# A change to a kernel

A Trainium2 kernel in raw Bass. Each change is traced through the code before it is run; then its result is given, and at the end why.

## The inputs

From the reference program:

~~~python
D_MODEL = 1024
BATCH = 1
SEQ = 512
DEPTH = 1
MIX_WIDTH = D_MODEL
ATTN_WIDTH = D_MODEL // 2
HGRN_WIDTH = MIX_WIDTH - ATTN_WIDTH
DIFF_HEADS = 4
DIFF_VDIM = ATTN_WIDTH // DIFF_HEADS
DIFF_QK = DIFF_VDIM // 2
Q_BLOCK = 128
HGRN_HEADS = 4
HGRN_DIM = HGRN_WIDTH // HGRN_HEADS
HGRN_CHUNK = 64
PEER_HEADS = 8
N_KEYS = 128
N_EXPERTS = N_KEYS * N_KEYS
PEER_TOPK = 16
PEER_QDIM = 256
PEER_QHALF = PEER_QDIM // 2
PEER_TOKEN_BLOCK = 128
N_MOD = 6
EPS = 1e-6
SPLIT_SIZES = [DIFF_HEADS * 2 * DIFF_QK, DIFF_HEADS * 2 * DIFF_QK, ATTN_WIDTH,
               HGRN_WIDTH, HGRN_WIDTH, HGRN_WIDTH, HGRN_WIDTH]
IN_COLS = sum(SPLIT_SIZES)
SPLIT_POINTS = [int(v) for v in np.cumsum(SPLIT_SIZES)[:-1]]
kernel_name = "hybrid_diffattn_hgrn2_peer_block"
_drawn_inputs = setup_inputs
def setup_inputs(seed: int = 0) -> dict:
    key = jax.random.key(seed)
    ks = jax.random.split(key, 20)
    f32 = jnp.float32
    D = D_MODEL
    nrm = lambda k, shp, s: jax.random.normal(k, shp, f32) * s
    gain = lambda k, shp: 1.0 + 0.02 * jax.random.normal(k, shp, f32)
    return {
        "x": nrm(ks[0], (BATCH, SEQ, D), 1.0),
        "c": nrm(ks[1], (BATCH, D), 1.0),
        "w_ada": nrm(ks[2], (DEPTH, D, N_MOD * D), 0.5 * D ** -0.5),
        "b_ada": nrm(ks[3], (DEPTH, N_MOD * D), 0.02),
        "g_pre_mix": gain(ks[4], (DEPTH, D)),
        "g_post_mix": gain(ks[5], (DEPTH, D)),
        "g_pre_ffn": gain(ks[6], (DEPTH, D)),
        "g_post_ffn": gain(ks[7], (DEPTH, D)),
        "w_in": nrm(ks[8], (DEPTH, D, IN_COLS), D ** -0.5),
        "lam_qk": nrm(ks[9], (DEPTH, 4, DIFF_QK), 0.1),
        "g_diff_sub": gain(ks[10], (DEPTH, DIFF_VDIM)),
        "lb_theta": nrm(ks[11], (DEPTH + 1, HGRN_WIDTH), 0.1),
        "g_hgrn_out": gain(ks[12], (DEPTH, HGRN_DIM)),
        "w_out": nrm(ks[13], (DEPTH, MIX_WIDTH, D), MIX_WIDTH ** -0.5),
        "w_pq": nrm(ks[14], (DEPTH, D, PEER_HEADS * PEER_QDIM), D ** -0.5),
        "sub_keys": nrm(ks[15], (DEPTH, PEER_HEADS, 2, N_KEYS, PEER_QHALF), PEER_QHALF ** -0.5),
        "expert_u": nrm(ks[16], (DEPTH, N_EXPERTS, D), D ** -0.5),
        "expert_v": nrm(ks[17], (DEPTH, N_EXPERTS, D), D ** -0.5),
    }
def setup_inputs(seed=0):
    import zlib
    import numpy as np
    out = dict(_drawn_inputs(seed))
    spreads = {}
    factors = {'g_post_ffn': 8.0, 'lam_qk': 3.484, 'lb_theta': 4.566, 'g_hgrn_out': 3.08}
    for name, (base, spread) in spreads.items():
        noise = np.random.default_rng([zlib.crc32(name.encode()), seed]).standard_normal(out[name].shape)
        drawn = base * np.exp(spread * noise) if base else spread * noise
        out[name] = __import__('jax').numpy.asarray(drawn.astype(out[name].dtype))
    for name, factor in factors.items():
        out[name] = (out[name] * factor).astype(out[name].dtype)
    return out
~~~

## The kernel

This version passes the check below. Parts that the changes do not touch are left out, as marked.

~~~python
from contextlib import ExitStack
import concourse.bass as bass
from concourse import mybir
F32 = mybir.dt.float32
F32R = mybir.dt.float32r
BF16 = mybir.dt.bfloat16
U32 = mybir.dt.uint32
ALU = mybir.AluOpType
ACT = mybir.ActivationFunctionType
AX_X = mybir.AxisListType.X
P = 128
D = 1024
S = 512
TT = S // P
KC = D // P
# ... lines 16 to 19 left out
PH = 8
TOPK = 16
NKEY = 128
# ... lines 23 to 27 left out
RAW = 4
SPLIT = (2, 4)
UNIT = 1024
JG = 4
GROUPS = NKEY // JG
TB = 32
DT = TT - 1
LONE = TT - DT
SD = DT * P
SO = LONE * P
NTB = SD // TB
SLOTS = PH * TOPK
FETCH = DT + RAW - 1
CHUNK_K = 16
KEPT = 28
# ... lines 43 to 45 left out
        self.sem = sem
# ... lines 47 to 51 left out
class LoopSteps:
    def __init__(self, sem, i, each):
        self.sem, self.i, self.each = sem, i, each
# ... lines 55 to 59 left out
    def done(self):
        assert self.n == self.each, self.n
class Memory:
    pass
def build(nc, a):
    with ExitStack() as outer:
        m = Memory()
        def sb(name, shape, dt=F32, stack=outer):
            return stack.enter_context(nc.sbuf_tensor(name, shape, dt))
        def sem(name):
            return outer.enter_context(nc.semaphore(name))
        m.sb, m.sem = sb, sem
# ... lines 72 to 85 left out
        m.rowg = sb("rowg", [P, 2, D])
# ... lines 87 to 89 left out
        m.gsub = sb("sub_gains", [P, 2])
        m.unit_landed = [sem(f"unit_landed{i}") for i in range(RAW)]
        m.unit_hi = sem("unit_hi")
        m.unit_lo = sem("unit_lo")
        m.unit_used = sem("unit_used")
        m.unit_evac = sem("unit_evac")
        m.units = 0
        m.evacs = 0
        stage_project(nc, a, m)
        stage_mix(nc, a, m)
        m.actT = sb("actT", [P, 2, KC, S], F32R)
        m.split = SPLIT[1]
# ... lines 102 to 108 stand in the diff
        m.iota_bf = m.room[:, at + NKEY:at + NKEY + NKEY * ROUND // 2].bitcast(BF16).rearrange("p (k t) -> p k t", t=ROUND)
        m.iota_end = at + NKEY + NKEY * ROUND // 2
        m.raw = m.sb("raw3", [P, RAW, UNIT])
        m.hl = m.sb("hl3", [P, 2, SPLIT[1], UNIT], F32R)
        stage_join(nc, a, m)
        stage_select(nc, a, m)
        m.v_raw = m.sb("v_raw", [P, JG, D])
        m.v_landed = [sem(f"v_landed{j}") for j in range(JG)]
        m.stored = [sem("stored0"), sem("stored1")]
        stage_gates(nc, a, m)
        m.gates_landed = [sem("gates_landed0"), sem("gates_landed1")]
        m.gates_in = m.sb("group_gates", [P, 2, NTB, JG, TB])
        m.acts_in = m.sb("acts_in", [P, JG, SD])
        m.kept = m.sb("kept_acts", [P, KEPT, S])
        stage_rest(nc, a, m)
        stage_experts(nc, a, m)
def units_load(nc, sp, m, src, raw, n0, count, after=None, done=0):
# ... lines 126 to 140 left out
def units_hi(nc, act, m, raw, hl, n0, count, done=0):
    def body(i, k, first):
        for u in range(done if first else 0, RAW):
# ... lines 144 to 146 left out
            nc.scalar.activation(hl[:, 0, u % m.split, :], raw[:, u, :], ACT.Copy).then_inc(m.unit_hi, 1)
# ... lines 148 to 151 left out
def unit_lo(nc, dve, m, raw, hl, u, n):
    dve.wait_ge(m.unit_hi, n + 1)
    nc.vector.tensor_tensor(hl[:, 1, u % m.split, :], raw[:, u, :], hl[:, 0, u % m.split, :].bitcast(F32),
                            ALU.subtract).then_inc(m.unit_lo, 1)
PASSES = ((0, 0), (0, 1), (1, 0))
def column_units_pe(nc, pe, m, hl, n0, e0, count, piece_lo=None):
# ... lines 158 to 199 left out
def row_units_dve(nc, dve, m, raw, hl, dst, n0, e0, groups, after=None, done=0, evac=None,
                  between=None):
# ... lines 202 to 271 left out
def split_act(nc, act, m, actT, banks, piece, transposed, bank_free, piece_lo, hi_ready, modulated, sh, between=None,
              turned=None):
    for dc in range(KC):
# ... lines 275 to 283 left out
        nc.scalar.activation(actT[:, 0, dc, :], piece[:, dc % 2, :], ACT.Copy).then_inc(hi_ready, 1)
def modulate(nc, m, out, x, modulated, sh, dc):
    if not modulated:
        return nc.scalar.activation(out, x, ACT.Copy)
    return nc.scalar.activation(out, x, ACT.Identity, scale=m.scale[:, dc:dc + 1], bias=m.mod[:, sh + dc:sh + dc + 1])
def split_dve(nc, dve, actT, piece, hi_ready, piece_lo, between=None):
    for dc in range(KC):
# ... lines 291 to 293 left out
        nc.vector.tensor_tensor(actT[:, 1, dc, :], piece[:, dc % 2, :], actT[:, 0, dc, :].bitcast(F32),
                                ALU.subtract).then_inc(piece_lo, 1)
def stage_project(nc, a, m):
# ... lines 297 to 311 left out
    with ExitStack() as own:
# ... lines 313 to 323 left out
        spare = m.projT[:, KC * S:]
# ... lines 325 to 342 left out
        def _(sp):
# ... lines 344 to 363 left out
            pair(PAIRS_FIRST[1], spare, m.ada_landed[3])
# ... lines 365 to 415 left out
        def _(act):
# ... lines 417 to 421 left out
            for t in range(TT):
                nc.scalar.activation(xn[:, t, :], x[:, t, :], ACT.Copy, scale=m.rstd[:, t:t + 1]).then_inc(xn_ready, 1)
            for dc in range(KC):
                act.wait_ge(transposed, dc + 1)
                nc.scalar.activation(xT[:, dc, :], m.psum[dc % 2][:], ACT.Copy).then_inc(bank_free, 1)
            for u in range(2):
                act.wait_ge(m.unit_landed[u], 16)
                nc.scalar.activation(hl[:, 0, u, :], raw[:, u, :], ACT.Copy).then_inc(m.unit_hi, 1)
            act.wait_ge(bank_free, KC)
            act.wait_ge(scale_ready, 1)
            for dc in range(KC):
# ... lines 433 to 437 left out
                nc.scalar.activation(m.actT[:, 0, dc, :], xT[:, dc, :], ACT.Copy).then_inc(hi_ready, 1)
# ... lines 439 to 453 left out
        def _(dve):
# ... lines 455 to 460 left out
            ada_dve(nc, dve, m, acc, spare, 1)
# ... lines 462 to 476 left out
            for dc in range(KC):
                dve.wait_ge(hi_ready, dc + 1)
                nc.vector.tensor_tensor(m.actT[:, 1, dc, :], xT[:, dc, :], m.actT[:, 0, dc, :].bitcast(F32),
                                        ALU.subtract).then_inc(piece_lo, 1)
# ... lines 481 to 493 left out
            nc.vector.tensor_tensor(theta[:, 0:HEADS], theta[:, 0:HEADS], theta[:, HEADS:2 * HEADS],
                                    ALU.subtract).then_inc(theta_diff, 1)
# ... lines 496 to 558 left out
def stage_mix(nc, a, m):
    with ExitStack() as own:
        def sb(name, shape, dt=F32):
            return m.sb(name, shape, dt, own)
# ... lines 563 to 622 left out
        def _(act):
# ... lines 624 to 626 left out
            for n in range(STEPS_A + LAST):
# ... lines 628 to 636 left out
                if n >= 3:
                    h, t = divmod(n - 3, TT)
                    act.wait_ge(attn_out, n - 2)
                    A(cat[:, t, h * HD:(h + 1) * HD], m.psum[5][:, 0:HD], ACT.Copy).then_inc(attn_read, 1)
                if 2 <= n < STEPS_A + 2:
# ... lines 642 to 645 left out
                    A(mixedT[:, n % 2, 0:k], m.psum[4][:, 0:k], ACT.Copy).then_inc(mixedT_ready, 1)
# ... lines 647 to 666 left out
                for i in KB_AT.get(n, ()):
                    act.wait_ge(kb_tr, i + 1)
                    A(kbT[:, i, :], m.psum[6 + i % 2][:], ACT.Copy).then_inc(kbT_ready, 1)
# ... lines 670 to 675 left out
            def scale_out(t):
                act.wait_ge(inverses, t + 1)
                for h in range(HEADS):
                    last = A(cat[:, t, (HEADS + h) * HD:(HEADS + h + 1) * HD], m.psum[t][:, h * HD:(h + 1) * HD],
                             ACT.Copy, scale=ss[:, 1, t, h:h + 1])
# ... lines 681 to 694 left out
        def _(dve):
# ... lines 696 to 702 left out
            m.dve.then(dve, V.tensor_tensor(lams[:, 0:1], lams[:, 3:4], lams[:, 2:3], ALU.subtract))
# ... lines 704 to 745 left out
            for n in range(STEPS_A + LAST):
# ... lines 747 to 771 left out
                if item is not None:
                    if item == 0:
# ... lines 774 to 776 left out
                        V.tensor_tensor(e, bv, ref, ALU.subtract).then_inc(diff_ready, 1)
                    elif item == "kb":
                        dve.wait_ge(f_ready, 2 * len(LEVELS))
                        e = E[:, 1, :].rearrange("p (n c) -> p n c", c=CHUNK)
                        V.tensor_tensor(e, last_b.to_broadcast([P, HEADS * NCH, CHUNK]), b_k, ALU.subtract
                                        ).then_inc(diff_ready, 1)
                    else:
# ... lines 784 to 788 left out
                        V.tensor_tensor(e, bv, ref, ALU.subtract).then_inc(diff_ready, 1)
# ... lines 790 to 913 left out
def stage_join(nc, a, m):
    h2T = m.actT
    with ExitStack() as own:
# ... lines 917 to 925 left out
        sem = m.sem
# ... lines 927 to 963 left out
        def _(act):
            A = nc.scalar.activation
            rounds = n0 // RAW
            def hi(n):
# ... lines 968 to 970 left out
                A(hl[:, 0, n % RAW, :], raw[:, n % RAW, :], ACT.Copy).then_inc(m.unit_hi, 1)
# ... lines 972 to 979 left out
            for dc in range(KC):
                act.wait_ge(cat_tr, dc + 1)
                A(catT[:, 0, dc, :], m.psum[dc % 4][:], ACT.Copy, scale=m.gsub[:, dc // HEADS:dc // HEADS + 1]
# ... lines 983 to 1003 left out
            for dc in range(KC):
# ... lines 1005 to 1012 left out
                A(h2T[:, 0, dc, :], piece[:, dc % 4, :], ACT.Copy).then_inc(hi_ready, 1)
# ... lines 1014 to 1016 left out
        def _(dve):
# ... lines 1018 to 1020 left out
            def times_gain(g, t):
                dve.wait_ge(squared, g * TT + t + 1)
                V.tensor_tensor(y[:, t, g * S:(g + 1) * S], m.psum[4 + t][:], m.rowg[:, 0, g * S:(g + 1) * S], ALU.mult
                                ).then_inc(m.unit_evac, 1)
            for dc in range(KC):
                dve.wait_ge(cat_hi, dc + 1)
                V.scalar_tensor_tensor(catT[:, 1, dc, :], m.psum[dc % 4][:], m.gsub[:, dc // HEADS:dc // HEADS + 1],
                                       catT[:, 0, dc, :].bitcast(F32), ALU.mult, ALU.subtract).then_inc(cat_lo, 1)
# ... lines 1029 to 1032 left out
            for c in range(4):
                dve.wait_ge(row_ready, c + 1)
                m.dve.then(dve, V.tensor_copy(m.rowg[:, c // 2, (c % 2) * S:(c % 2 + 1) * S], m.psum[c][:]))
# ... lines 1036 to 1066 left out
            for dc in range(KC):
                dve.wait_ge(hi_ready, dc + 1)
                V.tensor_tensor(h2T[:, 1, dc, :], piece[:, dc % 4, :], h2T[:, 0, dc, :].bitcast(F32), ALU.subtract
# ... lines 1070 to 1139 left out
PRE = GROUPS
# ... lines 1141 to 1153 left out
def stage_select(nc, a, m):
    with ExitStack() as own:
        def sb(name, shape, dt=F32):
            return m.sb(name, shape, dt, own)
        qT = sb("qT", [P, RAW, S])
        keys = sb("keys", [P, HJ * NKEY])
        raw, hl = m.raw, m.hl
        scores = sb("key_scores", [P, HJ, TT * NKEY])
        early = qT[:, 0:2, :]
        rest = sb("rest", [P, 2 * TT, NKEY])
# ... lines 1164 to 1173 left out
        n = 3 * DT * SLOTS
        slots = room[:, 0:n].rearrange("p (t w n) -> p t w n", t=DT, w=3)
        slots_u = room[:, n:n + 3 * TT * SLOTS].bitcast(U32).rearrange("p (w t n) -> p w t n", t=TT, w=3)
        chosen = room[:, TT * D - TT * SLOTS:].rearrange("p (t h k) -> p t h k", t=TT, h=PH)
        n = m.iota_end
        places = room[:, n:n + NCAND]
        token = room[:, n + NCAND:n + NCAND + LONE]
        n += NCAND + LONE
        total = room[:, n:n + TT * PH].rearrange("p (t h) -> p t h", t=TT)
        sem = m.sem
# ... lines 1184 to 1195 left out
        def _(sp):
            sp.dma_start(keys[:], a.keys).then_inc(keys_landed, 16)
            units_load(nc, sp, m, a.w_pq, raw, n0, HJ, done=RAW)
            def body(i, first):
                for u in range(RAW):
# ... lines 1201 to 1203 left out
                    if not (first and u < 2):
                        sp.wait_ge(m.unit_evac, i + (e0 + HJ + u - 1))
                        sp.dma_start(a.early[bass.ds(i + (u - 2), 1), :, :].rearrange("a p f -> p (a f)"),
                                     early[:, u % 2, :]).then_inc(early_stored[u % 2], 16)
# ... lines 1208 to 1213 left out
            for u in range(2):
                sp.wait_ge(m.unit_evac, e0 + HJ + early_units - 1 + u)
                sp.dma_start(a.early[early_units - 2 + u], early[:, u, :]).then_inc(early_stored[u], 16)
        @block.gpsimd
        def _(pool):
            g = nc.gpsimd
            for out, pattern, step in ((places, [[1, NCAND]], 0), (m.iota, [[1, NKEY]], 0),
                                       (m.iota_bf, [[1, NKEY], [0, ROUND]], 0), (token, [[P, LONE]], 1)):
                g.iota(out, pattern, base=SD if step else 0, channel_multiplier=step,
                       allow_small_or_imprecise_dtypes=True).then_inc(iota_ready, 1)
            def codes(k, b):
                pool.wait_ge(index_ready, k)
                g.tensor_copy(vf[:, b, 0], vi[:, b, 0:TT, :]).then_inc(places_ready, 1)
                g.tensor_scalar(vf[:, b, 1], vi[:, b, TT:, :], float(NKEY), None, ALU.mult).then_inc(places_ready, 1)
# ... lines 1228 to 1231 left out
            def low(n):
                u = n % RAW
                pool.wait_ge(m.unit_hi, n0 + n + 1)
                g.tensor_tensor(hl[:, 1, u, :], raw[:, u, :], hl[:, 0, u, :].bitcast(F32),
                                ALU.subtract).then_inc(m.unit_lo, 1)
# ... lines 1237 to 1242 left out
        def _(act):
            def hi(i, k, u):
                act.wait_ge(m.unit_landed[u], k * 16 + (n0 // RAW + 1) * 16)
                act.wait_ge(m.unit_used, i + (n0 - m.split + 1 + u))
                nc.scalar.activation(hl[:, 0, u % m.split, :], raw[:, u, :], ACT.Copy).then_inc(m.unit_hi, 1)
            def read_queries(i, u):
                act.wait_ge(m.unit_used, i + (n0 + u + 1))
                nc.scalar.activation(qT[:, u % RAW, :], m.psum[u % 2][:], ACT.Copy).then_inc(m.unit_evac, 1)
            def read_scores(i, u):
                act.wait_ge(scored, i + (u + 1))
                nc.scalar.activation(scores[:, bass.ds(i + u, 1), :].rearrange("p a n -> p (a n)"),
                                     m.psum[2 + u % RAW][:], ACT.Copy).then_inc(scores_read, 1)
# ... lines 1255 to 1265 left out
            def early_round(i, k, first):
                for u in range(RAW):
# ... lines 1268 to 1270 left out
                    elif not first or u >= 1:
# ... lines 1272 to 1274 left out
                        nc.scalar.activation(early[:, (u - 1) % 2, :], m.psum[(u - 1) % 2][:], ACT.Gelu
# ... lines 1276 to 1286 left out
            for t in range(DT):
                act.wait_ge(slots_tr, t + 1)
                nc.scalar.activation(m.slotsT[:, :, t * P:(t + 1) * P],
                                     m.psum[4 + t][:, 0:3 * P].rearrange("p (w n) -> p w n", w=3), ACT.Copy
# ... lines 1291 to 1293 left out
            nc.scalar.activation(early[:, 1, :], m.psum[1][:], ACT.Gelu).then_inc(m.unit_evac, 1)
            act.wait_ge(slots_read, DT)
        @block.vector
        def _(dve):
# ... lines 1298 to 1343 left out
            V.tensor_tensor(tops, tops, total.rearrange("p t h -> p (t h)").unsqueeze(2)
                            .to_broadcast([P, TT * PH, TOPK]), ALU.subtract).then_inc(shifted, 1)
# ... lines 1346 to 1348 left out
            for t in range(TT):
                to = slots[:, t, 2, :] if t < DT else m.own_gate[:, t - DT, :]
# ... lines 1351 to 1356 left out
            st.then(dve, V.tensor_scalar(slots_u[:, 0], slots_u[:, 2], NKEY - 1, None, ALU.bitwise_and))
# ... lines 1358 to 1360 left out
            for b in range(LONE):
# ... lines 1362 to 1364 left out
        def _(pe):
# ... lines 1366 to 1375 left out
            def score(i, u, first):
# ... lines 1377 to 1381 left out
                for t in range(TT):
                    last = nc.tensor.matmul(m.psum[2 + u % RAW][:, t * P:(t + 1) * P],
                                            qT[:, u % RAW, t * P:(t + 1) * P],
                                            keys[:, bass.ds((i + u) * NKEY, NKEY)], start=True, stop=True)
# ... lines 1386 to 1410 left out
    m.evacs += HJ + early_units
ROUND = 8
ACT_ROWS = 4
PER = 4
CHUNKS = ROUND // PER
GATE_PAIRS = SD // (2 * TB)
BUFS = 2
DROW = NKEY * SD + 1024
def stage_gates(nc, a, m):
    with ExitStack() as own:
        def sb(name, shape, dt=F32):
# ... lines 1422 to 1433 stand in the diff
        gated = sem("gated")
        gates_read = [sem("gates_read_by_act"), sem("gates_read_by_dve")]
        acts_stored = m.acts_stored = [sem(f"acts_stored{i}") for i in range(RAW)]
        stored = m.stored
        n0, e0 = m.units, m.evacs
        rounds = SD // ROUND
        count = rounds
        per_half = TB // ROUND
        pool_n = ROUND - ACT_ROWS
        block = own.enter_context(nc.Block())
        def chunk_bank(b, c):
            return m.psum[2 + CHUNKS * (b % BUFS) + c]
        @block.sync
        def _(sp):
            def store_acts(n):
                sp.wait_ge(m.unit_evac, e0 + n + 1)
                sp.dma_start(a.early[EARLY + n], acts[:, n % RAW, :]).then_inc(acts_stored[n % RAW], 16)
            def store_gates(q):
# ... lines 1452 to 1454 left out
                dst = a.gates[:, 0:NKEY * SD].rearrange("p (g n) -> p g n", n=NTB * JG * TB)
                sp.dma_start(dst[:, 0:GROUPS, q * JG * TB:(q + 1) * JG * TB],
                             gates[:, k, :, :].rearrange("p (g j) t -> p g (j t)", j=JG)).then_inc(stored[k], 16)
# ... lines 1458 to 1465 left out
        def _(pool):
            def body(i, first):
                for b in range(per_half):
                    pool.wait_ge(hits_ready, i * per_half + (b + 1))
                    if not (first and b < BUFS):
                        pool.wait_ge(gated, i * (per_half * CHUNKS) + (b + 1 - BUFS) * CHUNKS)
                    n = bass.ds(i * TB + b * ROUND, pool_n)
                    nc.gpsimd.tensor_tensor(
                        onehot1[:, b % BUFS, 0:pool_n, :].rearrange("p t k -> p k t"), hits[:, b % BUFS, :, 0:pool_n],
                        slotsT[:, 2, n].unsqueeze(1).to_broadcast([P, NKEY, pool_n]), ALU.mult
# ... lines 1476 to 1480 left out
        def _(act):
            A = nc.scalar.activation
            def hi(n):
                act.wait_ge(m.unit_landed[n % RAW], (n0 // RAW + n // RAW + 1) * 16)
                act.wait_ge(m.unit_used, n0 - m.split + 1 + n)
                A(hl[:, 0, n % m.split, :], raw[:, n % RAW, :], ACT.Copy).then_inc(m.unit_hi, 1)
            def gelu(n):
                act.wait_ge(m.unit_used, n0 + n + 1)
                if n >= RAW:
                    act.wait_ge(acts_stored[n % RAW], 16 * (n // RAW))
                A(acts[:, n % RAW, :], m.psum[n % 2][:], ACT.Gelu).then_inc(m.unit_evac, 1)
            def scale_rows(r):
                act.wait_ge(hits_ready, r + 1)
                if r >= BUFS:
                    act.wait_ge(gated, (r + 1 - BUFS) * CHUNKS)
                for u in range(pool_n, ROUND):
                    at = r * ROUND + u
                    last = A(onehot1[:, r % BUFS, u, :], hits[:, r % BUFS, :, u], ACT.Copy,
                             scale=slotsT[:, 2, at:at + 1])
                last.then_inc(act_rows, 1)
            def read_gates(r):
# ... lines 1502 to 1505 left out
                at = r % per_half * ROUND
                A(gates[:, k, :, at:at + PER], chunk_bank(r, 0)[:].rearrange("p (t j) -> p j t", t=PER), ACT.Copy
# ... lines 1508 to 1517 left out
        def _(dve):
            V = nc.vector
            m.dve.then(dve, V.tensor_copy(first_bf[:], slotsT[:, 0, :]))
            def low(n):
                dve.wait_ge(m.unit_hi, n0 + n + 1)
                V.tensor_tensor(hl[:, 1, n % m.split, :], raw[:, n % RAW, :], hl[:, 0, n % m.split, :].bitcast(F32),
                                ALU.subtract).then_inc(m.unit_lo, 1)
            def onehots(r):
                if r >= BUFS:
                    dve.wait_ge(gated, (r + 1 - BUFS) * CHUNKS)
                n = slice(r * ROUND, (r + 1) * ROUND)
                V.tensor_tensor(hits[:, r % BUFS], iota_bf,
                                first_bf[:, n].unsqueeze(1).to_broadcast([P, NKEY, ROUND]), ALU.is_equal
                                ).then_inc(hits_ready, 1)
                V.tensor_tensor(onehot2[:, r % BUFS], iota.unsqueeze(1).to_broadcast([P, ROUND, NKEY]),
                                slotsT[:, 1, n].unsqueeze(2).to_broadcast([P, ROUND, NKEY]), ALU.is_equal
                                ).then_inc(second_ready, 1)
            def read_second_half(r):
# ... lines 1536 to 1539 left out
                at = r % per_half * ROUND + PER
                V.tensor_copy(gates[:, k, :, at:at + PER], chunk_bank(r, 1)[:].rearrange("p (t j) -> p j t", t=PER)
# ... lines 1542 to 1549 left out
        def _(pe):
# ... lines 1551 to 1560 left out
            def round_(i, b, first):
                pe.wait_ge(pool_rows, i * per_half + (b + 1))
                pe.wait_ge(second_ready, i * per_half + (b + 1))
                for c in range(CHUNKS):
                    if not (first and b < BUFS):
                        pe.wait_ge(gates_read[c], i * per_half + (b - BUFS + 1))
                    if c == pool_n // PER:
                        pe.wait_ge(act_rows, i * per_half + (b + 1))
                    for k in range(PER):
                        u = c * PER + k
                        last = nc.tensor.matmul(chunk_bank(b, c)[:, k * NKEY:(k + 1) * NKEY],
                                                onehot1[:, b % BUFS, u, :], onehot2[:, b % BUFS, u, :],
                                                start=True, stop=True)
                    last.then_inc(gated, 1)
            def body(i, first):
                for n in range(per_half):
                    tile(i, n, first)
                    round_(i, n, first)
            body(0, True)
            with pe.Fori(1, rounds // per_half) as i:
                body(i, False)
            tile(count // per_half, 0, False)
# ... lines 1583 to 1588 stand in the diff
        sem = m.sem
        acts_stored, stored_before = m.acts_stored, SD // ROUND // RAW
        gates_landed = m.gates_landed
# ... lines 1592 to 1603 stand in the diff
        def _(sp):
            size = NTB * JG * TB
            def load_gates(g):
                if g >= 2:
                    sp.wait_ge(weighed, (g - 1) * JG)
                at = (first_group + g) * size
                sp.dma_start(gates[:, g % 2].rearrange("p b j t -> p (b j t)"), a.gates[:, at:at + size]
                             ).then_inc(gates_landed[g % 2], 16)
            def store(n):
                sp.wait_ge(weighed, n + 1)
                sp.dma_start(a.early[WEIGHED_FROM + n], kept[:, n % KEPT, :]).then_inc(acts_stored[n % RAW], 16)
            for k in range(2):
                sp.wait_ge(m.stored[k], 16 * GATE_PAIRS)
            for u in range(RAW):
                sp.wait_ge(acts_stored[u], 16 * stored_before)
            load_gates(0)
# ... lines 1620 to 1634 stand in the diff
            def hi(n):
                act.wait_ge(m.unit_landed[n % RAW], (n0 // RAW + n // RAW + 1) * 16)
                act.wait_ge(m.unit_used, n0 - m.split + 1 + n)
# ... lines 1638 to 1648 stand in the diff
            def hi_of_v(n):
                act.wait_ge(m.v_landed[n], 16)
                act.wait_ge(m.unit_used, n0 + count - RAW + n + 1)
                A(hl[:, 0, n, :], m.v_raw[:, n, :], ACT.Copy).then_inc(m.v_hi, 1)
            for n in range(count):
                if n + 2 < count:
# ... lines 1655 to 1665 stand in the diff
            def low(n):
                dve.wait_ge(m.unit_hi, n0 + n + 1)
                V.tensor_tensor(hl[:, 1, n % m.split, :], raw[:, n % RAW, :], hl[:, 0, n % m.split, :].bitcast(F32),
                                ALU.subtract).then_inc(m.unit_lo, 1)
            def weigh(n):
                g, j = divmod(n, JG)
                if j == 0:
                    dve.wait_ge(gates_landed[g % 2], (g // 2 + 1) * 16)
                dve.wait_ge(m.unit_evac, e0 + n + 1)
                part = kept[:, n % KEPT, 0:SD].rearrange("p (b t) -> p b t", t=TB)
                V.tensor_tensor(part, part, gates[:, g % 2, :, j, :], ALU.mult).then_inc(weighed, 1)
            def lo_of_v(n):
                dve.wait_ge(m.v_hi, n + 1)
                V.tensor_tensor(hl[:, 1, n, :], m.v_raw[:, n, :], hl[:, 0, n, :].bitcast(F32), ALU.subtract
                                ).then_inc(m.v_lo, 1)
# ... lines 1681 to 1693 stand in the diff
                for u in range(1 if first else 0, RAW):
                    pe.wait_ge(m.unit_lo, i + (n0 + 1 + u))
                    if not (first and u < 2):
                        pe.wait_ge(m.unit_evac, i + (e0 - 1 + u))
                    for kc in range(KC):
                        for j, (x, z) in enumerate(PASSES):
                            last = nc.tensor.matmul(m.psum[u % 2][:], hl[:, x, u % m.split, kc * P:(kc + 1) * P],
                                                    m.actT[:, z, kc, :], start=(kc == 0 and j == 0),
                                                    stop=(kc == KC - 1 and j == 2))
                    last.then_inc(m.unit_used, 1)
# ... lines 1704 to 1710 stand in the diff
    return m.psum[2 + half * DT + t]
def expert_tile(nc, pe, m, w, i, j, first, final, bank_done=None):
    pe.wait_ge(m.v_lo, i + (j + 1))
    pe.wait_ge(m.w_ready, i + (j + 1))
    places = [(t, half) for half in range(2) for t in range(DT)]
    if final:
        places.sort()
    for t, half in places:
        for k, (x, z) in enumerate(PASSES):
            last = nc.tensor.matmul(bank(m, t, half)[:], w[:, x, t * P:(t + 1) * P],
                                    m.hl[:, z, j, half * S:(half + 1) * S],
                                    start=(first and k == 0), stop=(final and k == 2))
        if final:
            last.then_inc(bank_done, 1)
    if not final:
        last.then_inc(m.v_used, 1)
def group_order():
    kinds = (("plain", 0, WEIGHED_FROM // JG), ("stored", WEIGHED_FROM // JG, (NKEY - KEPT) // JG),
             ("kept", (NKEY - KEPT) // JG, GROUPS))
    places = [((g - lo + 0.5 - 0.4 * (kind == "kept")) / (hi - lo), g, kind)
              for kind, lo, hi in kinds for g in range(lo, hi)]
    return [(g, kind) for _, g, kind in sorted(places)]
SEQUENCE = group_order()
TILES = [g * JG + j for g, _ in SEQUENCE for j in range(JG)]
def stage_experts(nc, a, m):
    with ExitStack() as own:
        def sb(name, shape, dt=F32):
            return m.sb(name, shape, dt, own)
        v_raw, v, gates, acts, kept = m.v_raw, m.hl, m.gates_in, m.acts_in, m.kept
        free = m.actT[:].rearrange("p a k s -> p (a k s)")
        w = free[:, 0:2 * JG * SD].rearrange("p (a j t) -> p a j t", a=2, j=JG)
# ... lines 1742 to 1756 stand in the diff
        fetch_landed = [sem(f"fetch_landed{i}") for i in range(FETCH)]
        act_landed = [sem("own_act_landed0"), sem("own_act_landed1")]
        fetch_read, own_weighed, own_added = sem("fetch_read"), sem("own_weighed"), sem("own_added")
        squares, roots, out_ready = sem("squares5"), sem("roots5"), sem("out_ready")
        part_ready, bank_done = sem("part_ready5"), sem("bank_done5")
        parts = sb("sumsq_parts5", [P, 2, TT])
        first_part = sb("first_part5", [P, TT])
        x2_landed, out_stored = sem("x2_landed"), sem("out_stored")
        tiles = NKEY
        chunks = SLOTS // CHUNK_K
        first_row = 8
        kinds = [kind for _, kind in SEQUENCE]
        plain_at = [n for n in range(NKEY) if kinds[n // JG] == "plain"]
        block = own.enter_context(nc.Block())
        def kind(n):
            return kinds[n // JG]
        def plain_before(n):
            return sum(JG for k in kinds[:n // JG] if k == "plain") + (n % JG if kind(n) == "plain" else 0)
        def loads_before(n):
            return sum(k != "kept" for k in kinds[:n // JG])
        def source(n):
            if kind(n) == "plain":
                return weighed[:, plain_before(n) % 3, :]
            if kind(n) == "stored":
                return acts[:, n % JG, :]
            return kept[:, (TILES[n] - WEIGHED_FROM) % KEPT, 0:SD]
        @block.sync
        def _(sp):
            size = NTB * JG * TB
            last_load = [None]
            def load_v(n):
                j = n % JG
                sp.wait_ge(v_lo, n - JG + 1)
                sp.dma_start(v_raw[:, j, :], a.v[TILES[n]]).then_inc(v_landed[j], 16)
            def load_acts(n):
                j = n % JG
                earlier = [i for i in range(n // JG) if kinds[i] != "kept"]
                if earlier:
                    sp.wait_ge(w_ready, earlier[-1] * JG + j + 1)
                if kind(n) == "stored":
                    r = TILES[n] - WEIGHED_FROM
                    sp.wait_ge(acts_stored[r % RAW], 16 * (stored_before + r // RAW + 1))
                sp.dma_start(acts[:, j, :], a.early[TILES[n], :, 0:SD]).then_inc(acts_landed[j], 16)
            def load_gates(s):
                q = plain_before(s * JG) // JG
                if q >= 2:
                    sp.wait_ge(weighed_done, (q - 1) * JG)
                at = SEQUENCE[s][0] * size
                sp.dma_start(gates[:, q % 2].rearrange("p b j t -> p (b j t)"), a.gates[:, at:at + size]
                             ).then_inc(gates_landed[q % 2], 16)
            for s in range(GROUPS + 1):
# ... lines 1808 to 1816 stand in the diff
                sp.dma_start(v_raw[:, t, :], a.x2[:, t, :]).then_inc(x2_landed, 16)
            for i, t in enumerate(LAST_TILES):
                sp.wait_ge(out_ready, i + 1)
                sp.dma_start(a.out[t * P:(t + 1) * P, :], v_raw[:, t, :]).then_inc(out_stored, 16)
            sp.wait_ge(out_stored, 16 * TT)
        @block.gpsimd
        def _(pool):
            rows_of_v = a.v.rearrange("j p d -> (j p) d")
            acts_of_u = a.early.rearrange("n p (t o) -> (n p t) o", o=1)
            def fetch_row(k):
                if k >= FETCH:
                    pool.wait_ge(fetch_read, k - FETCH + 1)
# ... lines 1829 to 1832 left out
            def fetch_act(k):
                nc.gpsimd.indirect_dma_start(
                    out=own_act[:, k:k + 1], out_offset=None, in_=acts_of_u,
# ... lines 1836 to 1839 left out
            for u in range(RAW):
                pool.wait_ge(acts_stored[u], 16 * (stored_before + (NKEY - WEIGHED_FROM) // RAW))
            for k in range(CHUNK_K):
                fetch_act(k)
            for c in range(chunks):
                if 1 <= c < chunks - 1:
                    pool.wait_ge(own_weighed, c)
                for k in range(c * CHUNK_K, (c + 1) * CHUNK_K):
                    if c < chunks - 1:
                        fetch_act(k + CHUNK_K)
                    if k + FETCH < SLOTS:
                        fetch_row(k + FETCH)
        @block.scalar
        def _(act):
            A = nc.scalar.activation
            def hi_of_w(n):
                if kind(n) == "plain":
                    act.wait_ge(weighed_done, plain_before(n) + 1)
                elif kind(n) == "stored":
                    act.wait_ge(acts_landed[n % JG], (loads_before(n) + 1) * 16)
                if n >= JG:
                    act.wait_ge(v_used, n - JG + 1)
                A(w[:, 0, n % JG, :], source(n), ACT.Copy).then_inc(w_hi, 1)
            def hi_of_v(n):
                j = n % JG
                act.wait_ge(v_landed[j], (n // JG + 1) * 16)
                if n >= JG:
# ... lines 1867 to 1875 stand in the diff
                    if t < DT:
                        act.wait_ge(bank_done, 2 * t + half + 1)
                        x = bank(m, t, half)[:]
                    else:
                        act.wait_ge(own_added, 1)
                        x = y[:, t, half * S:(half + 1) * S]
                    A(square[:, half, :], x, ACT.Square, accum_out=parts[:, half, t:t + 1]).then_inc(squares, 1)
                    act.wait_ge(squares, 2 * i + half + 1)
                act.wait_ge(part_ready, i + 1)
                A(m.rstd[:, t:t + 1], parts[:, 1, t:t + 1], ACT.Sqrt, bias=first_part[:, t:t + 1], scale=1.0 / D
                  ).then_inc(roots, 1)
        @block.vector
        def _(dve):
            V = nc.vector
            def weigh(n):
                if kind(n) != "plain":
                    return
                j, i = n % JG, plain_before(n)
                q = i // JG
                if j == 0:
                    dve.wait_ge(gates_landed[q % 2], ((rest_groups + 1 - q % 2) // 2 + q // 2 + 1) * 16)
                dve.wait_ge(acts_landed[j], (loads_before(n) + 1) * 16)
                if i >= 3:
                    dve.wait_ge(w_ready, plain_at[i - 3] + 1)
                V.tensor_tensor(weighed[:, i % 3, :].rearrange("p (b t) -> p b t", t=TB),
                                acts[:, j, :].rearrange("p (b t) -> p b t", t=TB), gates[:, q % 2, :, j, :],
                                ALU.mult).then_inc(weighed_done, 1)
            def lo_of_v(n):
                j = n % JG
                dve.wait_ge(v_hi, n + 1)
                V.tensor_tensor(v[:, 1, j, :], v_raw[:, j, :], v[:, 0, j, :].bitcast(F32), ALU.subtract
                                ).then_inc(v_lo, 1)
            def lo_of_w(n):
                dve.wait_ge(w_hi, n + 1)
                V.tensor_tensor(w[:, 1, n % JG, :], source(n), w[:, 0, n % JG, :].bitcast(F32), ALU.subtract
                                ).then_inc(w_ready, 1)
            def weigh_own(c):
                dve.wait_ge(act_landed[c % 2], 16 * CHUNK_K * (c // 2 + 1))
                ks = slice(c * CHUNK_K, (c + 1) * CHUNK_K)
                V.tensor_tensor(w3[:, ks], own_act[:, ks], m.own_gate[:, 0, ks], ALU.mult).then_inc(own_weighed, 1)
                dve.wait_ge(own_weighed, c + 1)
            def add_row(k):
                dve.wait_ge(fetch_landed[k % FETCH], 16 * (k // FETCH + 1))
                total = own_sum[k % 2]
                if k < 2:
                    ins = V.tensor_scalar(total, fetched[k % FETCH], w3[:, k:k + 1], None, ALU.mult)
                else:
                    dve.wait_ge(fetch_read, k - 1)
                    ins = V.scalar_tensor_tensor(total, fetched[k % FETCH], w3[:, k:k + 1], total, ALU.mult, ALU.add)
                ins.then_inc(fetch_read, 1)
            def own_rows(n):
                steps = tiles - first_row
                i = n - first_row
                if i >= 0:
                    for k in range(i * SLOTS // steps, (i + 1) * SLOTS // steps):
                        if k % CHUNK_K == 0:
# ... lines 1932 to 1941 stand in the diff
            V.tensor_tensor(y[:, DT, :], own_sum[0], own_sum[1], ALU.add).then_inc(own_added, 1)
            dve.wait_ge(x2_landed, 16 * TT)
            dve.wait_ge(own_added, 1)
            for i, t in enumerate(LAST_TILES):
                for half in range(2):
                    part = y[:, t, half * S:(half + 1) * S]
                    dve.wait_ge(squares, 2 * i + half + 1)
                    if half == 0:
                        V.tensor_scalar(first_part[:, t:t + 1], parts[:, 0, t:t + 1], 1.0 / D, EPS, ALU.mult, ALU.add
                                        ).then_inc(part_ready, 1)
                    x = bank(m, t, half)[:] if t < DT else part
                    m.dve.then(dve, V.tensor_tensor(part, x, m.rowg[:, 1, half * S:(half + 1) * S], ALU.mult))
                dve.wait_ge(roots, i + 1)
                m.dve.then(dve, V.reciprocal(m.rstd[:, t:t + 1], m.rstd[:, t:t + 1]))
                V.scalar_tensor_tensor(v_raw[:, t, :], y[:, t, :], m.rstd[:, t:t + 1], v_raw[:, t, :], ALU.mult,
                                       ALU.add).then_inc(out_ready, 1)
# ... lines 1958 to 1964 stand in the diff
            for j in range(JG):
                expert_tile(nc, pe, m, w[:, :, j, :], NKEY - JG, j, False, j == JG - 1, bank_done)
def kernel(**inputs):
    import numpy as np
    import concourse.bacc as bacc
    from concourse.bass_utils import run_bass_kernel_spmd
    def get(name):
        return np.asarray(inputs[name])
    def columns(w):
        n = w.shape[1] // P
        return w.reshape(KC, P, n, P).transpose(2, 1, 0, 3).reshape(n, P, KC * P)
# ... lines 1976 to 1983 left out
    arrays = {
# ... lines 1985 to 1997 left out
        "keys": get("sub_keys")[0].transpose(3, 0, 1, 2).reshape(P, HJ * NKEY),
        "u": get("expert_u")[0].reshape(NKEY, NKEY, KC, P).transpose(1, 3, 2, 0).reshape(NKEY, P, D),
        "v": get("expert_v")[0].reshape(NKEY, NKEY, D).transpose(1, 0, 2),
# ... lines 2001 to 2007 left out
    a.early = nc.dram_tensor("early_activations", (PRE * JG, P, S), F32).ap()
    a.gates = nc.dram_tensor("expert_gates", (P, DROW), F32).ap()
# ... lines 2010 to 2013 left out
~~~

## The check

Each version is built for the chip and then run in the instruction-level simulator with its race detector on. The run must end, and the outputs must be finite and agree with the reference within bounds. A version can fail by a data race, a semaphore race, a deadlock, NaN or inf, wrong values, a read of memory that it has not written, or a refusal by the build. The simulator fills memory that was never written with NaN and refuses most reads of bytes that still belong to an earlier tile.

## Change 1, to the kernel above

~~~diff
--- before.py
+++ after.py
@@ -102,7 +102,10 @@
         m.slotsT = sb("slotsT", [P, 3, SD])
         m.own_index = sb("own_index", [P, LONE, SLOTS], U32)
         m.own_at = sb("own_at", [P, LONE, SLOTS], U32)
-        m.own_gate = sb("own_gate", [P, LONE, SLOTS])
+        spare = m.rowg[:, 0, :]
+        m.own_gate = spare[:, 0:LONE * SLOTS].rearrange("p (b n) -> p b n", b=LONE)
+        m.own_act = spare[:, LONE * SLOTS:(LONE + 1) * SLOTS]
+        m.own_weights = spare[:, (LONE + 1) * SLOTS:(LONE + 2) * SLOTS]
         m.room = m.rows[:].rearrange("p t d -> p (t d)")
         at = 3 * (DT + TT) * SLOTS
         m.iota = m.room[:, at:at + NKEY]
@@ -1422,12 +1425,12 @@
             return m.sb(name, shape, dt, own)
         slotsT, raw, hl = m.slotsT, m.raw, m.hl
         iota, iota_bf = m.iota, m.iota_bf
-        gates = sb("gates", [P, 2, NKEY, TB])
-        first_bf = sb("first_bf", [P, SD], BF16)
-        hits = sb("first_hits", [P, BUFS, NKEY, ROUND], BF16)
+        acts = sb("gate_acts", [P, RAW, S])
         onehot1 = sb("onehot1", [P, BUFS, ROUND, NKEY])
         onehot2 = sb("onehot2", [P, BUFS, ROUND, NKEY])
-        acts = sb("gate_acts", [P, RAW, S])
+        hits = sb("first_hits", [P, BUFS, NKEY, ROUND], BF16)
+        first_bf = sb("first_bf", [P, SD], BF16)
+        gates = sb("gates", [P, 2, NKEY, TB])
         sem = m.sem
         hits_ready, second_ready = sem("hits_ready"), sem("second_ready")
         pool_rows, act_rows = sem("pool_rows"), sem("act_rows")
@@ -1583,6 +1586,8 @@
     m.units += count
     m.evacs += count
 WEIGHED_FROM = EARLY + SD // ROUND
+CLEAR = 5
+MADE = 2
 def stage_rest(nc, a, m):
     with ExitStack() as own:
         raw, hl, kept, gates = m.raw, m.hl, m.kept, m.gates_in
@@ -1592,12 +1597,13 @@
         weighed = sem("rest_weighed")
         m.v_hi, m.v_lo, m.w_hi, m.w_ready = sem("v_hi"), sem("v_lo"), sem("w_hi"), sem("w_ready")
         m.v_used = sem("v_used")
-        m.w0 = m.sb("first_weighed", [P, 2, SD], F32R)
+        m.w0 = m.sb("first_weighed", [P, MADE, 2, SD], F32R)
+        m.acts_landed = [sem(f"acts_landed{j}") for j in range(JG)]
         n0, e0 = m.units, m.evacs
         count = NKEY - WEIGHED_FROM
-        assert SEQUENCE[0][1] == "kept"
-        first = TILES[0] - WEIGHED_FROM
-        source = kept[:, first % KEPT, 0:SD]
+        assert SEQUENCE[0][1] == "kept" and SEQUENCE[1][1] == "plain"
+        def first_kept(n):
+            return kept[:, (TILES[n] - WEIGHED_FROM) % KEPT, 0:SD]
         first_group = WEIGHED_FROM // JG
         block = own.enter_context(nc.Block())
         @block.sync
@@ -1620,15 +1626,21 @@
             load_gates(1)
             for u in range(2):
                 sp.wait_ge(m.early_stored[u], 16 * EARLY // 2)
-            for j in range(JG):
-                sp.dma_start(m.v_raw[:, j, :], a.v[TILES[j]]).then_inc(m.v_landed[j], 16)
             for n in range(RAW, count + RAW):
+                if n % JG == 1 and 3 <= n // JG < 7:
+                    j = n // JG - 3
+                    sp.dma_start(m.v_raw[:, j, :], a.v[TILES[j]]).then_inc(m.v_landed[j], 16)
                 if n < count:
                     sp.wait_ge(m.unit_lo, n0 + n - RAW + 1)
                     sp.dma_start(raw[:, n % RAW, :], a.u[WEIGHED_FROM + n]).then_inc(m.unit_landed[n % RAW], 16)
                 store(n - RAW)
                 if n % JG == 3 and 2 <= n // JG < count // JG:
                     load_gates(n // JG)
+            for j in range(JG):
+                sp.dma_start(m.acts_in[:, j, :], a.early[TILES[JG + j], :, 0:SD]).then_inc(m.acts_landed[j], 16)
+            for j in range(MADE):
+                sp.wait_ge(m.v_lo, j + 1)
+                sp.dma_start(m.v_raw[:, j, :], a.v[TILES[JG + j]]).then_inc(m.v_landed[j], 16)
         @block.scalar
         def _(act):
             A = nc.scalar.activation
@@ -1638,11 +1650,9 @@
                 A(hl[:, 0, n % m.split, :], raw[:, n % RAW, :], ACT.Copy).then_inc(m.unit_hi, 1)
             def gelu(n):
                 act.wait_ge(m.unit_used, n0 + n + 1)
-                if n == 0:
+                if n == CLEAR:
                     for k in range(2):
                         act.wait_ge(m.stored[k], 16 * GATE_PAIRS)
-                    for u in range(RAW):
-                        act.wait_ge(acts_stored[u], 16 * stored_before)
                 if n >= KEPT:
                     act.wait_ge(acts_stored[n % RAW], 16 * (stored_before + (n - KEPT) // RAW + 1))
                 A(kept[:, n % KEPT, :], m.psum[n % 2][:], ACT.Gelu).then_inc(m.unit_evac, 1)
@@ -1655,11 +1665,12 @@
                     hi(n + 2)
                 if n >= 1:
                     gelu(n - 1)
-            hi_of_v(0)
-            act.wait_ge(weighed, first + 1)
-            A(m.w0[:, 0, :], source, ACT.Copy).then_inc(m.w_hi, 1)
-            hi_of_v(1)
+            for n in range(MADE):
+                hi_of_v(n)
+                act.wait_ge(weighed, TILES[n] - WEIGHED_FROM + 1)
+                A(m.w0[:, n, 0, :], first_kept(n), ACT.Copy).then_inc(m.w_hi, 1)
             gelu(count - 1)
+            hi_of_v(MADE)
         @block.vector
         def _(dve):
             V = nc.vector
@@ -1681,13 +1692,18 @@
             for n in range(count):
                 if n + 2 < count:
                     low(n + 2)
-                if n >= 1:
+                if n == 3:
+                    weigh(0)
+                    weigh(1)
+                if n >= 3:
                     weigh(n - 1)
-            lo_of_v(0)
-            dve.wait_ge(m.w_hi, 1)
-            V.tensor_tensor(m.w0[:, 1, :], source, m.w0[:, 0, :].bitcast(F32), ALU.subtract).then_inc(m.w_ready, 1)
-            lo_of_v(1)
+            for n in range(MADE):
+                lo_of_v(n)
+                dve.wait_ge(m.w_hi, n + 1)
+                V.tensor_tensor(m.w0[:, n, 1, :], first_kept(n), m.w0[:, n, 0, :].bitcast(F32), ALU.subtract
+                                ).then_inc(m.w_ready, 1)
             weigh(count - 1)
+            lo_of_v(MADE)
         @block.tensor
         def _(pe):
             def body(i, first):
@@ -1704,7 +1720,7 @@
             body(0, True)
             with pe.Fori(1, count // RAW) as k:
                 body(k * RAW, False)
-            expert_tile(nc, pe, m, m.w0, 0, 0, True, False)
+            expert_tile(nc, pe, m, m.w0[:, 0], 0, 0, True, False)
     m.units += count
     m.evacs += count
 def bank(m, t, half):
@@ -1742,15 +1758,14 @@
         weighed = m.slotsT
         square = m.raw[:, 0, :].rearrange("p (i t) -> p i t", i=2)
         own_sum = [m.rows[:, DT, :], m.raw[:, RAW - 1, :]]
-        own_act = sb("own_act", [P, SLOTS])
-        w3 = sb("own_weights", [P, SLOTS])
+        own_act, w3 = m.own_act, m.own_weights
         y = m.rows
         fetched = [m.rows[:, t, :] for t in range(DT)] + [m.raw[:, t, :] for t in range(RAW - 1)]
         sem = m.sem
         v_landed = m.v_landed
         gates_landed = m.gates_landed
         rest_groups = (NKEY - WEIGHED_FROM) // JG
-        acts_landed = [sem(f"acts_landed{j}") for j in range(JG)]
+        acts_landed = m.acts_landed
         v_hi, v_lo, weighed_done = m.v_hi, m.v_lo, sem("weighed_done")
         w_hi, w_ready, v_used = m.w_hi, m.w_ready, m.v_used
         acts_stored, stored_before = m.acts_stored, SD // ROUND // RAW
@@ -1808,9 +1823,9 @@
                 if s < GROUPS and kinds[s] == "plain":
                     load_gates(s)
                 for j in range(JG):
-                    if s < GROUPS and kinds[s] != "kept":
+                    if 2 <= s < GROUPS and kinds[s] != "kept":
                         load_acts(s * JG + j)
-                    if 1 <= s < GROUPS:
+                    if 1 <= s < GROUPS and not (s == 1 and j < MADE):
                         load_v(s * JG + j)
             for t in range(TT):
                 sp.wait_ge(v_lo, tiles - JG + t + 1)
@@ -1867,9 +1882,9 @@
                     act.wait_ge(v_used, n - JG + 1)
                 A(v[:, 0, j, :], v_raw[:, j, :], ACT.Copy).then_inc(v_hi, 1)
             for n in range(tiles):
-                if n + 1 < tiles:
+                if MADE <= n + 1 < tiles:
                     hi_of_w(n + 1)
-                if n + 2 < tiles:
+                if MADE < n + 2 < tiles:
                     hi_of_v(n + 2)
             for i, t in enumerate(LAST_TILES):
                 for half in range(2):
@@ -1932,10 +1947,10 @@
                             weigh_own(k // CHUNK_K)
                         add_row(k)
             for n in range(tiles):
-                if n + 2 < tiles:
+                if MADE < n + 2 < tiles:
                     weigh(n + 2)
                     lo_of_v(n + 2)
-                if n + 1 < tiles:
+                if MADE <= n + 1 < tiles:
                     lo_of_w(n + 1)
                 own_rows(n)
             dve.wait_ge(fetch_read, SLOTS)
@@ -1958,7 +1973,7 @@
         @block.tensor
         def _(pe):
             for j in range(1, JG):
-                expert_tile(nc, pe, m, w[:, :, j, :], 0, j, False, False)
+                expert_tile(nc, pe, m, m.w0[:, j] if j < MADE else w[:, :, j, :], 0, j, False, False)
             with pe.Fori(1, GROUPS - 1) as g:
                 for j in range(JG):
                     expert_tile(nc, pe, m, w[:, :, j, :], g * JG, j, False, False)
~~~

### Trace

1. The hunks in order.
- Build: `own_gate`, `own_act` and `own_weights` become views of `m.rowg[:, 0, :]`.
- `stage_gates`: allocation order is now `acts`, `onehot1`, `onehot2`, `hits`, `first_bf`, `gates`.
- Constants `CLEAR = 5`, `MADE = 2`; `w0` gains a dimension of 2; `acts_landed` moves to `stage_rest`.
- SP of `stage_rest`: `v` loads move into the loop at n = 13, 17, 21, 25; loads of `acts_in` and two further `v_raw` rows are added at the end.
- ACT: the wait on `stored` moves from n = 0 to n = 5, the wait on `acts_stored` goes, and two tiles of `w0` are made.
- DVE: `weigh(0)` and `weigh(1)` are held back to n = 3; two low halves of `w0` are made.
- PE: `m.w0[:, 0]` is used. `stage_experts`: the trips for the tiles already made are skipped.

2. Views in `rowg`. LONE = 4 - 3 = 1 and SLOTS = 128, so the three views take floats 0..127, 128..255 and 256..383 of the 1024 in row 0. Does a late reader of row 0 remain? `times_gain` reads `m.rowg[:, 0, ...]` in `stage_join`, whose block precedes `stage_select`; the last stage reads `m.rowg[:, 1, ...]`. `own_act` is written by `fetch_act` and `w3` by `weigh_own` before use. No overlap shows.

3. Overlay of `stage_gates` by `gates_in`, `acts_in` and `kept`. Bytes per partition, relative to the end of `v_raw`, taking allocation as a stack: `acts` 0..8192, `onehot1` to 16384, `onehot2` to 24576, `hits` to 28672, `first_bf` (384 × 2 = 768) to 29440, `gates` (8192 floats) to 62208. The later tensors: `gates_in` 3072 floats, 0..12288; `acts_in` to 18432; `kept` slots of 2048 bytes from 18432.
Slot 4 ends at 28672 and slot 5 covers 28672..30720, which enters `gates`. So the first slot that must await the gate stores is 5, which equals `CLEAR`. `acts` lies under `gates_in` alone, and SP waits `acts_stored[u], 16 * stored_before` ahead of `load_gates(0)`. The removed ACT wait on `acts_stored` therefore protected bytes that `kept` no longer shares. This closes.

4. The DVE loop of `stage_rest`, first trips. The printed text is `low(n + 2)`, then `if n == 3: weigh(0); weigh(1)`, then `if n >= 3: weigh(n - 1)`. The order is therefore:
- n = 0: `low(2)`
- n = 1: `low(3)`
- n = 2: `low(4)`
- n = 3: `low(5)`, `weigh(0)`, `weigh(1)`, `weigh(2)`
- n = 4: `low(6)`, `weigh(3)`
Before the change, `weigh(0)` came at n = 1, after `low(3)`. Does anything that `low(5)` needs depend on `weigh(0)`?

5. What `low(5)` needs. It has `dve.wait_ge(m.unit_hi, n0 + n + 1)`, so `unit_hi` of n0 + 6. That sixth increment of the stage's units comes from `hi(5)` on ACT, issued at ACT's trip n = 3. `hi(5)` waits `m.unit_landed[1]` for `(n0 // RAW + 1 + 1) * 16`, one load more than unit 1 gave. With RAW = 4, unit 5 is the second unit of this stage in raw slot 1. Its load is the DMA that SP issues at its own trip n = 5.

6. SP's trips. The loop is `for n in range(RAW, count + RAW)`.
- n = 4: 4 % 4 is 0, so no `v` load; SP waits `unit_lo` for n0 + 1, which unit 0 meets; it issues the load of unit 4 into `raw[:, 0, :]`; then `store(0)`.
- `store(0)` starts with `sp.wait_ge(weighed, n + 1)`, so `weighed >= 1`.
- n = 5: only after that does SP reach the load of unit 5.
`weighed` is the fresh semaphore `rest_weighed`; its only increment is in `weigh`. So the load of unit 5 lies behind `weigh(0)` on SP's own stream.

7. Could the chain be broken elsewhere? Units 0 to 3 occupy the four raw slots, and the SP loop begins at RAW with unit 4, so unit 5 has one printed load. Slot 1 cannot hold unit 5 earlier, since unit 1 sits there. `hi(5)` is ACT's alone and `low(5)` is DVE's alone; each of these streams takes its waits in program order. The condition `n + 2 < count` holds at n = 3, because the wrap logic of 28 `kept` slots presumes count above 28. The overview in the Trainium skill says that engines run their own streams and synchronize only through semaphores; `weigh(0)` and `low(5)` are both on DVE's stream, where program order keeps `weigh(0)` behind the wait of `low(5)`.

8. Progress of the others up to that point. ACT passes `hi(2)`, `hi(3)`, `gelu(0)`, `hi(4)` and `gelu(1)`: `unit_used` comes from PE for units already split. `hi(4)` needs unit 4, loaded at SP's n = 4 before `store(0)`, so `low(4)` succeeds too. ACT then stops at `hi(5)`, DVE at `low(5)`, SP at `weighed >= 1`. PE completes what `unit_lo` permits and then stops at unit 5. The cycle is: DVE awaits ACT, ACT awaits SP's load, SP awaits DVE's `weigh(0)`.
For comparison, the old trip n = 3 had `weigh(0)` finished two trips earlier, so SP could pass `store(0)`. In a steady trip n, `low(n + 2)` needs `store(n - 3)`, thus `weigh(n - 3)`, done at trip n - 2; after the change that fails at n = 3, where `weigh(0)` comes only after `low(5)`.

9. Remaining places. `expert_tile` for j = 1 reads `m.w0[:, 1]`, made by ACT and DVE of `stage_rest` with `w_ready` counting 2; the last stage's `hi_of_w` then starts from tile 2, matching `MADE <= n + 1`. `v_hi` reaches 3 in `stage_rest` and `hi_of_v` resumes at 3, matching `MADE < n + 2`. `acts_in` is loaded for `TILES[4..7]`, and `2 <= s` skips that group later. Space changes by +3072 bytes for `w0`, less 512 and 1024 for the tensors moved into `rowg`; the total cannot be formed from the printed lines.

10. Weighing. The overlay with `CLEAR = 5` is exact and the shifted tile counts agree. The wait cycle at trip n = 3 holds on every schedule, since it follows from program order on three streams and their three semaphore waits. The forecast is that the run stops in `stage_rest` with SP, ACT and DVE waiting on each other, a deadlock, before any value of the last stage is formed.

Verdict before the run: it deadlocks (chance of passing: 3 in 100).

### Result

The version deadlocked.

~~~text
DeadlockException: Deadlock detected!
simulate(): machine quiescent with 41 timeline(s) still parked — deadlock:
  core 0 I-6705: parked on SemWait { wait: SyncWait { sync_type: semaphore, id: 226, ant_name: Some("rest_weighed"), wait_mode: sem_ge_imm, wait_value: Some(1), wait_reg: None }, receive_overhead_ns: 0 }
  core 0 I-6952: parked on SemWait { wait: SyncWait { sync_type: semaphore, id: 104, ant_name: Some("unit_landed1"), wait_mode: sem_ge_imm, wait_value: Some(544), wait_reg: None }, receive_overhead_ns: 4 }
  core 0 I-7240: parked on SemWait { wait: SyncWait { sync_type: semaphore, id: 107, ant_name: Some("unit_hi"), wait_mode: sem_ge_imm, wait_value: Some(134), wait_reg: None }, receive_overhead_ns: 7 }
  core 0 I-7552: parked on SemWait { wait: SyncWait { sync_type: semaphore, id: 110, ant_name: Some("unit_evac"), wait_mode: sem_ge_reg, wait_value: None, wait_reg: Some("PE_tmp_7549") }, receive_overhead_ns: 29 }
[cut]
~~~

## Trying a fix

Steps 4 to 8 found it: `rest_weighed` 1 is SP's `store(0)`, `unit_landed1` 544 is ACT's `hi(5)`, and `unit_hi` 134 is DVE's `low(5)`, with `n0` 128. With `store(0)` ahead of the load of unit 5 on SP's stream, `weigh(0)` must precede `low(5)`; trip 2, after `low(4)`, is the latest such trip.

~~~diff
--- before.py
+++ after.py
@@ -1693,8 +1693,7 @@
                 if n + 2 < count:
                     low(n + 2)
-                if n == 3:
+                if n == 2:
                     weigh(0)
-                    weigh(1)
-                if n >= 3:
+                if n >= 2:
                     weigh(n - 1)
             for n in range(MADE):
~~~

After `low(4)`, DVE runs `weigh(0)` and `weigh(1)`; their values come from `gelu(0)` and `gelu(1)`, neither of which needs unit 5. SP then passes `store(0)` and loads unit 5. Later, `low(n + 2)` needs only `weigh(n - 3)`, already issued. Each unit is still weighed once. The risk left is a race in the `CLEAR` overlay or the tiles made early, hidden so far; the recount of their slots and semaphore counts agrees. Chance of passing: 88 in 100.

The patched version passed the check.

The run confirms that an earlier `weigh(0)` cures the fault; it was not made on a chip. The cause's "is the latest such trip" is too strong: both postponed weighs could stay at trip 3 if placed before `low(n + 2)`. The patch gives up part of the delay: `weigh(1)` is back at trip 2, its place before the change, and `weigh(0)` is held back one trip instead of two. No hunk was tested alone.

## Why change 1 failed

A wait can end only if its producer does not stand, on its own stream, behind work that the wait holds up. Before the change, `weigh(0)` ran at trip 1, after `low(3)`, whose unit needed no store first. The rule comes from program order and waits; the Trainium skill's page on debugging hangs lists an unsatisfiable set of semaphore waits as a cause. A chip would hang too (not run).

The trace in hindsight. The forecast was right. Steps 4 to 6 decided it.

Step 8 is false in "PE completes what `unit_lo` permits and then stops at unit 5". PE stops at unit 4: `low(4)` is done, but with i = 4 and u = 0 the wait is `unit_evac` >= e0 + 3, while only `gelu(0)` and `gelu(1)` have run, giving e0 + 2. The message shows PE on `unit_evac`.

Step 7's claims that count exceeds 28 and that units 0 to 3 fill the raw slots rested on left-out lines; the parked waits for unit 5 confirm what mattered. The patched version leaves the overlay and `MADE` lines as they were, which settles those doubts for the simulator.

To carry over. When a change postpones a producer such as `weigh(0)` by some loop trips, check whether another engine's stream waits for it ahead of anything, such as a load, that the postponing stream must have, directly or through a third engine, before it reaches the producer. Run the first trips by hand.
